# A change to a kernel

A Trainium2 kernel in Tile. Each change is traced through the code before it is run; then its result is given, and at the end why.

## The inputs

From the reference program:

~~~python
D_MODEL = 1024
BATCH = 1
SEQ = 1024
DEPTH = 1
CHUNK = 64
Q_BLOCK = 128
MIX_WIDTH = D_MODEL
RW_HEADS = 8
RW_HEAD_DIM = 64
RW_WIDTH = RW_HEADS * RW_HEAD_DIM
RW_DECAY_LORA = 64
RW_AAA_LORA = 64
RW_GATE_LORA = 128
RW_GN_EPS = 64e-5
MLA_HEADS = 4
MLA_NOPE_DIM = 64
MLA_ROPE_DIM = 32
MLA_V_DIM = 64
MLA_QK_DIM = MLA_NOPE_DIM + MLA_ROPE_DIM
MLA_Q_RANK = 256
MLA_KV_RANK = 128
MLA_WIDTH = MLA_HEADS * MLA_V_DIM
ROPE_THETA = 10000.0
SB_HEADS = 4
SB_HEAD_DIM = 64
SB_WIDTH = SB_HEADS * SB_HEAD_DIM
FFN_HIDDEN = -(-8 * D_MODEL // (3 * 256)) * 256
NORM_EPS = 1e-6
NEG_INF = -1e30
RW_SPLITS = (RW_WIDTH, RW_WIDTH, RW_WIDTH, RW_DECAY_LORA, RW_AAA_LORA, RW_GATE_LORA)
RW_COLS = sum(RW_SPLITS)
REST_SPLITS = (MLA_Q_RANK, MLA_KV_RANK, MLA_ROPE_DIM, SB_WIDTH, SB_WIDTH, SB_WIDTH)
IN_COLS = RW_COLS + sum(REST_SPLITS)
kernel_name = "hybrid_rwkv7_mla_stickbreak_trunk"
~~~

The reference program's inputs, by name, type and shape:

~~~text
x: float32 [1, 1024, 1024]
positions: int32 [1, 1024]
attn_norm_g: float32 [1, 1024]
w_in: float32 [1, 1024, 2976]
rw_shift_mu: float32 [1, 1792]
rw_w_up: float32 [1, 64, 512]
rw_w0: float32 [1, 512]
rw_a_up: float32 [1, 64, 512]
rw_a0: float32 [1, 512]
rw_g_up: float32 [1, 128, 512]
rw_k_k: float32 [1, 512]
rw_k_a: float32 [1, 512]
rw_r_k: float32 [1, 8, 64]
rw_ln_g: float32 [1, 512]
rw_ln_b: float32 [1, 512]
mla_cq_norm_g: float32 [1, 256]
mla_ckv_norm_g: float32 [1, 128]
mla_w_uq: float32 [1, 256, 384]
mla_w_ukv: float32 [1, 128, 512]
mla_q_norm_g: float32 [1, 96]
mla_k_norm_g: float32 [1, 96]
w_o: float32 [1, 1024, 1024]
ffn_norm_g: float32 [1, 1024]
ffn_w_gate: float32 [1, 1024, 2816]
ffn_w_up: float32 [1, 1024, 2816]
ffn_w_down: float32 [1, 2816, 1024]
~~~

## The kernel

This version passes the check below. Parts that the changes do not touch are left out, as marked.

~~~python
import math
from contextlib import ExitStack
import concourse.bass as bass
import concourse.tile as tile
from concourse import mybir
from concourse.masks import make_identity
from concourse._compat import with_exitstack
F32 = mybir.dt.float32
F32R = mybir.dt.float32r
BF16 = mybir.dt.bfloat16
I32 = mybir.dt.int32
AF = mybir.ActivationFunctionType
# ... lines 13 to 16 left out
P = 128
T = 1024
D = 1024
NT = T // P
ND = D // P
HALF = 512
L = 64
NCH = T // L
RWW = 512
RWH = 8
# ... lines 27 to 29 left out
C_CQ, C_CKV, C_KR, C_SQ, C_SK, C_SV = 1792, 2048, 2176, 2208, 2464, 2720
# ... lines 31 to 39 left out
def _two_pi_pieces(n, bits):
    out, rest, scale = [], 2 * math.pi, 2.0 ** (bits - 3)
    for _ in range(n):
# ... lines 43 to 48 left out
def trunk_kernel(ctx: ExitStack, tc: tile.TileContext, a: dict, out: bass.AP):
# ... lines 50 to 52 left out
    wp_cm = tc.tile_pool(name="wp", bufs=2, reuse_waits="tile")
    wp = wp_cm.__enter__()
    dr = ctx.enter_context(tc.tile_pool(name="dr", bufs=1, space=DRAM))
    psum = {}
    def psum_pool(name, **tags):
        if "cm" in psum:
            psum["cm"].__exit__(None, None, None)
        psum["cm"] = tc.tile_pool(name=name, bufs=1, space=PSUM, reuse_waits="tile")
        psum["pool"] = psum["cm"].__enter__()
        psum["tags"] = tags
    def bank(name, tag="b"):
        return psum["pool"].tile([P, HALF], F32, tag=tag, bufs=psum["tags"][tag], name=name)
    psum_pool("ps_a", b=8)
    def raw(ap):
        return ap.bitcast(F32)
# ... lines 68 to 70 left out
    def tt(eng, o, x, y, op):
        eng.tensor_tensor(o, x, y, op=op)
    use_ln_exp()
    bias_n = cp.tile([P, 6], F32, name="bias_n")
    ident = cp.tile([P, P], F32, name="ident")
    make_identity(nc, ident)
    for i, v in enumerate((1e-6, 1e-12, math.pi / 2, 1.0, 0.0)):
        nc.gpsimd.memset(bias_n[:, i : i + 1], v)
    EPS6, EPS12, HPI, one_c, zero_c = (bias_n[:, i : i + 1] for i in range(5))
    gB = cp.tile([P, D], F32, tag="gB", name="gB_attn")
    nc.gpsimd.dma_start(gB, a["attn_norm_g"][0].partition_broadcast(P))
    posi = cp.tile([P, NT], I32, name="posi")
    cosT = cp.tile([P, NT, 16], F32, name="cosT")
    sinT = cp.tile([P, NT, 16], F32, name="sinT")
    kr = cp.tile([P, NT, 32], F32, name="kr")
    vec = cp.tile([P, N_ROWS], F32, name="vec")
    omu = cp.tile([P, 14], F32, name="omu")
    oka = cp.tile([P, 4], F32, name="oka")
    nwa = cp.tile([P, 8], F32, name="nwa")
    def vcol(r):
        return vec[:, r : r + 1]
    d_a = dr.tile([RWH, NCH, L, L], F32, name="d_a")
    d_ch = dr.tile([NCH, P, 4 * RWW], F32, name="d_ch")
    d_lt = d_ch[:, :, 0 : 2 * RWW].rearrange("c p (h t) -> c p h t", h=RWH)
    d_rx = d_ch[:, :, 2 * RWW : 3 * RWW].rearrange("c p (h t) -> c p h t", h=RWH)
    d_bk = d_ch[:, :, 3 * RWW : 4 * RWW]
    d_v = dr.tile([T, RWW], F32, name="d_v")
    d_pl = dr.tile([RWW, NCH], F32, name="d_pl")
    d_x1t = dr.tile([RWH * NCH, L // 2, L // 2], F32, name="d_x1t")
    d_bv = dr.tile([4, P, T], F32, name="d_bv")
    d_sg = dr.tile([2, P, T], F32, name="d_sg")
    d_sq = dr.tile([4, P, T], F32, name="d_sq")
    d_sk = dr.tile([4, P, T], F32, name="d_sk")
    d_sv = dr.tile([4, T, P], F32, name="d_sv")
    d_mq = dr.tile([4, 2, 96, T], F32, name="d_mq")
    d_mk = dr.tile([4, 2, 96, T], F32, name="d_mk")
    d_mv = dr.tile([4, T, P], F32, name="d_mv")
    d_x1 = dr.tile([T, D], F32, name="d_x1")
    d_h = dr.tile([FFN, T], F32, name="d_h")
    def x8(name):
        return xp.tile([P, 4, HALF], F32R, tag="x8", bufs=8, name=name)
    def norm_transpose(pool, xt, gB, dsts, tb, tagp, bufs=2):
        xs = pool.tile([P, D], F32, tag="xs", bufs=bufs, name=f"xs{tagp}{tb}")
        ss = pool.tile([P, 2], F32, tag="ss", bufs=2, name=f"ss{tagp}{tb}")
        nc.scalar.activation(xs, xt, AF.Square, accum_out=ss[:, 0:1])
        nc.scalar.activation(ss[:, 1:2], ss[:, 0:1], AF.Ln, scale=1.0 / D, bias=EPS6)
        nc.scalar.activation(ss[:, 1:2], ss[:, 1:2], AF.Exp, scale=-0.5)
        nc.vector.scalar_tensor_tensor(xs, xt, ss[:, 1:2], gB, op0=ALU.mult, op1=ALU.mult)
        o = (tb % 4) * P
        for g in range(2):
            pp = bank(f"ptr{tagp}{tb}_{g}")
# ... lines 122 to 125 left out
            nc.scalar.activation(h[:, :, o : o + P], pv, AF.Copy)
            tt(nc.vector, l[:, :, o : o + P], pv, raw(h[:, :, o : o + P]), ALU.subtract)
    WMAX = 4 * 288
    def wtiles(name, n):
        r = wp.tile([P, WMAX], F32, tag="wr", bufs=3, name=f"wr_{name}")
        h = wp.tile([P, WMAX], F32R, tag="wh", bufs=2, name=f"wh_{name}")
        l = wp.tile([P, WMAX], F32R, tag="wl", bufs=2, name=f"wl_{name}")
        return r[:, 0:n], h[:, 0:n], l[:, 0:n]
    def wsplit(r, h, l):
        nc.scalar.activation(h, r, AF.Copy)
        tt(nc.gpsimd, l, r, raw(h), ALU.subtract)
# ... lines 137 to 149 left out
    def in_half(w, hf, name):
        o = bank(f"ip_{name}{hf}")
# ... lines 152 to 160 left out
        if name not in begun:
            begin_cols(c0, name)
        w, o = begun.pop(name)
        return [o, in_half(w, 1, name)]
    with tc.tile_pool(name="p0", bufs=2, reuse_waits="tile") as p0:
        xin = []
        for tb in range(NT):
            xt = p0.tile([P, D], F32, tag="xin", bufs=NT, name=f"xin{tb}")
            (nc.sync if tb % 2 == 0 else nc.scalar).dma_start(xt, a["x"][0, tb * P : (tb + 1) * P, :])
            xin.append(xt)
            if tb == 3:
                w_first = in_weights(12 * P, "wdad")
        def row_vectors():
            rows = p0.tile([N_ROWS, P], F32, name="rows")
            for r0, n, nm in ((R_MU, 14, "rw_shift_mu"), (R_W0, 4, "rw_w0"), (R_A0, 4, "rw_a0"), (R_KK, 4, "rw_k_k"),
                              (R_KA, 4, "rw_k_a"), (R_LNG, 4, "rw_ln_g"), (R_LNB, 4, "rw_ln_b"), (R_CQ, 2, "mla_cq_norm_g"),
                              (R_CKV, 1, "mla_ckv_norm_g")):
                nc.gpsimd.dma_start(rows[r0 : r0 + n, :], a[nm].rearrange("o (r c) -> (o r) c", c=P))
            nc.gpsimd.dma_start(rows[R_RK : R_RK + 4, :], a["rw_r_k"].rearrange("o (r e) c -> (o r) (e c)", e=2))
            pt = bank("pt_vec")
            nc.tensor.transpose(pt[:, 0:N_ROWS], rows, ident[0:N_ROWS, 0:N_ROWS])
            nc.vector.tensor_copy(vec, pt[:, 0:N_ROWS])
            nc.vector.tensor_scalar(omu, vec[:, R_MU : R_MU + 14], -1.0, 1.0, op0=ALU.mult, op1=ALU.add)
            nc.vector.tensor_scalar(oka, vec[:, R_KA : R_KA + 4], -1.0, 1.0, op0=ALU.mult, op1=ALU.add)
            nc.vector.tensor_scalar_mul(nwa, vec[:, R_W0 : R_W0 + 8], -1.0)
        for tb in range(NT):
            norm_transpose(p0, xin[tb], gB, xT[tb // 4], tb, "a", 4)
# ... lines 188 to 201 left out
    def shifted(dst, os_, cb):
        for hf in range(2):
            o, d_ = os_[hf], dst[hf]
            nc.scalar.activation(d_, o, AF.Copy, scale=omu[:, cb : cb + 1])
            if hf == 0:
                nc.vector.tensor_scalar_mul(car[:, cb : cb + 1], o[:, HALF - 1 : HALF], vcol(R_MU + cb))
            else:
                tt(nc.vector, d_[:, 0:1], d_[:, 0:1], car[:, cb : cb + 1], ALU.add)
            nc.vector.scalar_tensor_tensor(d_[:, 1:HALF], o[:, 0 : HALF - 1], vcol(R_MU + cb), d_[:, 1:HALF],
                                           op0=ALU.mult, op1=ALU.add)
    sp_cm = tc.tile_pool(name="sp", bufs=1)
    sp = sp_cm.__enter__()
    def stg(name, dt=F32R):
        return sp.tile([P, T], dt, tag="stg", bufs=4, name=name)
# ... lines 216 to 228 left out
    def kv_rows(kvw, tb):
        o = bank(f"kv{tb}")
        hf, s_ = tb // 4, slice((tb % 4) * P, (tb % 4) * P + P)
# ... lines 232 to 234 left out
        nc.scalar.activation(kr[:, tb, :], o[:, 0:32], AF.Copy)
        vhl = rows_vhl(sp, f"svhl{tb}")
        ov = o[:, 32:288].rearrange("p (h d) -> p h d", h=4)
        nc.scalar.activation(vhl[:, :, 0, :], ov, AF.Copy)
        tt(nc.vector, vhl[:, :, 1, :], ov, raw(vhl[:, :, 0, :]), ALU.subtract)
        nc.sync.dma_start(d_sv[:, tb * P : (tb + 1) * P, :].rearrange("h t d -> t h d"), raw(vhl).rearrange("p h s d -> p h (s d)"))
    def sb_block(c0, dst, blk, nm):
        os_ = inproj_cols(c0 + blk * P, f"{nm}{blk}")
        h, l = stg(f"sth{nm}{blk}"), stg(f"stl{nm}{blk}")
        for hf in range(2):
            ts_ = slice(hf * HALF, (hf + 1) * HALF)
            nc.scalar.activation(h[:, ts_], os_[hf], AF.Copy)
            tt(nc.vector, l[:, ts_], os_[hf], raw(h[:, ts_]), ALU.subtract)
        for e in range(2):
            nc.sync.dma_start(dst[2 * blk + e, 0:64, :], raw(h)[e * 64 : e * 64 + 64, :])
            nc.sync.dma_start(dst[2 * blk + e, 64:128, :], raw(l)[e * 64 : e * 64 + 64, :])
    with tc.tile_pool(name="qa", bufs=1) as qa:
# ... lines 252 to 256 left out
        nc.vector.scalar_tensor_tensor(cent, onesblk, -1.0 / 64, ident, op0=ALU.mult, op1=ALU.add)
# ... lines 258 to 263 left out
        rst = qa.tile([P, 8, 65], F32, name="rst")
        nc.gpsimd.memset(rst, 1.0)
        nc.gpsimd.memset(rst[:, :, 0:1], 0.0)
        sge = [qa.tile([P, 8, 65], F32, name=f"sge{i}") for i in range(2)]
        for t_ in sge:
            nc.gpsimd.memset(t_[:, :, 0:1], 0.0)
        plt = qa.tile([P, 4, NCH], F32, name="plt")
        lor = wp.tile([P, WMAX], F32, tag="wr", bufs=3, name="lor")[:, 0:RWW]
        nc.gpsimd.dma_start(lor[0:64, :], a["rw_w_up"][0])
        nc.gpsimd.dma_start(lor[64:128, :], a["rw_a_up"][0])
        lorh = qa.tile([P, RWW], F32R, name="lorh")
        lorl = qa.tile([P, RWW], F32R, name="lorl")
        wsplit(lor, lorh, lorl)
        wah = qa.tile([P, T], F32R, name="wah")
        wal = qa.tile([P, T], F32R, name="wal")
        def h2(name, tag, bufs=1):
            return qa.tile([P, HALF], F32, tag=tag, bufs=bufs, name=name)
        def ch8(ap):
            return ap.rearrange("p (c t) -> p c t", t=L)
        def wdad():
# ... lines 284 to 286 left out
            for hf in range(2):
                ts_ = slice(hf * HALF, (hf + 1) * HALF)
                nc.scalar.activation(wa[hf][0:64, :], wa[hf][0:64, :], AF.Tanh)
                nc.scalar.activation(wah[:, ts_], wa[hf], AF.Copy)
                tt(nc.vector, wal[:, ts_], wa[hf], raw(wah[:, ts_]), ALU.subtract)
            use_ln_exp()
        def lora(pr, hf, e, name):
            o = bank(name)
            rs, cs, ts_ = slice(e * 64, e * 64 + 64), slice(pr * P, pr * P + P), slice(hf * HALF, (hf + 1) * HALF)
            mm3(o, lorh[rs, cs], lorl[rs, cs], wah[rs, ts_], wal[rs, ts_], True, True)
            return o
        KRV = [[None] * 3 for _ in range(4)]
# ... lines 299 to 303 left out
        tmp = {}
        def sigmoid3(dst, o, bias, t_):
            nc.scalar.activation(t_, o, AF.Exp, scale=-1.0, bias=bias)
            nc.scalar.activation(t_, t_, AF.Ln, bias=one_c)
            nc.scalar.activation(dst, ch8(t_) if len(dst.shape) == 3 else t_, AF.Exp, scale=-1.0)
        def s1(pr, hf):
            n = f"{pr}_{hf}"
# ... lines 311 to 317 left out
            av = h2(f"av{n}", "av", 2)
            sigmoid3(av, oa, nwa[:, 4 + pr : 5 + pr], av)
            cs = qa.tile([P, 8, 65], F32, tag="cs", name=f"cs{n}")
            nc.vector.tensor_tensor_scan(cs.rearrange("p c t -> p (c t)"), rst.rearrange("p c t -> p (c t)"),
                                         sg.rearrange("p c t -> p (c t)"), 0.0, op0=ALU.mult, op1=ALU.add)
            Pe = qa.tile([P, 8, 65], F32, tag="Pe", bufs=2, name=f"Pe{n}")
            nc.scalar.activation(Pe, cs, AF.Exp, scale=-KAPPA)
            iP = h2(f"iP{n}", "iP", 2)
            nc.scalar.activation(ch8(iP), cs[:, :, 1:65], AF.Exp, scale=KAPPA)
            nc.gpsimd.tensor_copy(plt[:, pr, hf * 8 : hf * 8 + 8], Pe[:, :, 64])
            tmp[n] = (sq, av, Pe, iP)
        def s2(pr, hf):
            n = f"{pr}_{hf}"
            sq, av, Pe, iP = tmp[n]
            k_, r_ = KRV[pr][0][hf], KRV[pr][1][hf]
            oss = bank(f"ss{n}")
# ... lines 334 to 339 left out
            AR = qa.tile([P, 8, 2, L], F32, tag="AR", bufs=2, name=f"AR{n}")
            BK = qa.tile([P, 8, 2, L], F32, tag="BK", bufs=2, name=f"BK{n}")
            nc.vector.scalar_tensor_tensor(AR[:, :, 0, :], ch8(kkn), -1.0, Pe[:, :, 0:64], op0=ALU.mult, op1=ALU.mult)
            tt(nc.gpsimd, AR[:, :, 1, :], ch8(r_), Pe[:, :, 1:65], ALU.mult)
            tt(nc.vector, kkn, kkn, av, ALU.mult)
            tt(nc.vector, BK[:, :, 0, :], ch8(kkn), ch8(iP), ALU.mult)
            nc.vector.tensor_scalar(av, av, vcol(R_KA + pr), oka[:, pr : pr + 1], op0=ALU.mult, op1=ALU.add)
            tt(nc.vector, av, av, k_, ALU.mult)
            tt(nc.vector, BK[:, :, 1, :], ch8(av), ch8(iP), ALU.mult)
            nc.vector.scalar_tensor_tensor(av, av, vcol(R_RK + pr), r_, op0=ALU.mult, op1=ALU.mult)
            for e in range(2):
                cs_, rows_ = slice(hf * 8, hf * 8 + 8), slice(e * 64, e * 64 + 64)
                nc.sync.dma_start(d_lt[cs_, 0:64, 2 * pr + e, 0:64].rearrange("c k t -> k c t"), AR[rows_, :, 0, :])
                nc.sync.dma_start(d_rx[cs_, 0:64, 2 * pr + e, :].rearrange("c k t -> k c t"), AR[rows_, :, 1, :])
            tmp[n] = (AR, BK, av)
        def s3(pr, hf):
            n = f"{pr}_{hf}"
            AR, BK, rk = tmp[n]
            v_ = KRV[pr][2][hf]
            for q in range(2):
                c0 = hf * 8 + q * 4
                for e in range(2):
                    rows_ = slice(e * 64, e * 64 + 64)
                    og = bank(f"g{n}_{e}{q}")
                    for c in range(4):
                        nc.tensor.matmul(og[:, c * P : (c + 1) * P], BK[rows_, q * 4 + c].rearrange("p a t -> p (a t)"),
                                         AR[rows_, q * 4 + c].rearrange("p a t -> p (a t)"), start=True, stop=True)
                    gs = qa.tile([P, 4, P], F32, tag="gs", bufs=2, name=f"gs{n}_{e}{q}")
                    tt(nc.vector, gs, og.rearrange("p (c t) -> p c t", c=4), gmask[:, None, :].to_broadcast([P, 4, P]), ALU.mult)
# ... lines 369 to 372 left out
            tt(nc.vector, BKv, BKv, plt[:, pr, hf * 8 : hf * 8 + 8][:, :, None].to_broadcast([P, 8, 2 * L]), ALU.mult)
            ov = bank(f"vt{n}")
            for j in range(4):
                nc.tensor.matmul(ov[:, j * P : (j + 1) * P], v_[:, j * P : (j + 1) * P], cent, start=True, stop=True)
            st = qa.tile([P, 4, P], F32, tag="st", bufs=2, name=f"vs{n}")
            nc.scalar.activation(st, ov.rearrange("p (c t) -> p c t", c=4), AF.Copy)
            nc.sync.dma_start(d_v[hf * HALF : (hf + 1) * HALF, pr * P : (pr + 1) * P].rearrange("(j s) d -> s j d", s=P), st)
            ob = bank(f"bo{n}")
# ... lines 381 to 383 left out
            for q in range(2):
                c0 = hf * 8 + q * 4
                ot = bank(f"bkt{n}_{q}")
                for c in range(4):
                    nc.tensor.transpose(ot[:, c * P : (c + 1) * P], BKv[:, q * 4 + c], ident)
                st = qa.tile([P, 4, P], F32, tag="st", bufs=2, name=f"bks{n}_{q}")
                nc.scalar.activation(st, ot.rearrange("p (c t) -> p c t", c=4), AF.Copy)
                nc.sync.dma_start(d_bk[c0 : c0 + 4, :, pr * P : (pr + 1) * P].rearrange("c s d -> s c d"), st)
            if hf == 1:
                nc.sync.dma_start(d_pl[pr * P : (pr + 1) * P, :], plt[:, pr, :])
        def rotary():
            nc.gpsimd.dma_start(posi, a["positions"][0].rearrange("(b p) -> p b", p=P))
            ivf = qa.tile([P, 16], F32, name="ivf")
            for i, f in enumerate(INV_FREQ):
                nc.gpsimd.memset(ivf[:, i : i + 1], f)
            posf = qa.tile([P, NT], F32, name="posf")
            nc.vector.tensor_copy(posf, posi)
            ang, kq = cosT, sinT
            tt(nc.vector, ang, posf[:, :, None].to_broadcast([P, NT, 16]), ivf[:, None, :].to_broadcast([P, NT, 16]), ALU.mult)
            MAGIC = 1.5 * 2.0 ** 23
            for pieces in (_two_pi_pieces(9, 3), _two_pi_pieces(2, 20)):
                nc.vector.tensor_scalar(kq, ang, 1.0 / (2 * math.pi), MAGIC, op0=ALU.mult, op1=ALU.add)
                nc.vector.tensor_scalar_add(kq, kq, -MAGIC)
                for c in pieces:
                    nc.vector.scalar_tensor_tensor(ang, kq, -c, ang, op0=ALU.mult, op1=ALU.add)
# ... lines 409 to 414 left out
        for pr in range(4):
# ... lines 416 to 429 left out
        for tb in range(4):
            kv_rows(kvw, tb)
        s3(3, 0)
        s2(3, 1)
        for tb in range(4, 8):
# ... lines 435 to 441 stand in the diff
        while us > 0:
            if side:
                c = next(side[0], None)
                if c is None:
                    side.pop()
# ... lines 447 to 452 left out
    def bg_inproj(c0, name, consume):
        wh, wl = in_weights(c0, name)
        for hf in range(2):
            o = bank(f"ip_{name}{hf}")
            for d in range(ND):
                mm3(o, wh[:, d, :], wl[:, d, :], xT[hf][0][d // 4][:, d % 4, :], xT[hf][1][d // 4][:, d % 4, :],
                    d == 0, d == ND - 1)
                if d < ND - 1:
                    yield 0.65
            consume(hf, o)
            yield 0.65
    def bg_sb(c0, dst, blk, nm):
        h, l = stg(f"sth{nm}{blk}"), stg(f"stl{nm}{blk}")
        def consume(hf, o):
            ts_ = slice(hf * HALF, (hf + 1) * HALF)
            nc.scalar.activation(h[:, ts_], o, AF.Copy)
            tt(nc.vector, l[:, ts_], o, raw(h[:, ts_]), ALU.subtract)
        yield from bg_inproj(c0 + blk * P, f"{nm}{blk}", consume)
        for e in range(2):
            nc.sync.dma_start(dst[2 * blk + e, 0:64, :], raw(h)[e * 64 : e * 64 + 64, :])
            nc.sync.dma_start(dst[2 * blk + e, 64:128, :], raw(l)[e * 64 : e * 64 + 64, :])
    HB = L // 2
# ... lines 475 to 477 left out
    left, fin = {}, {}
    def pool_left(key, name):
        left[key + "_cm"] = tc.tile_pool(name=name, bufs=1, reuse_waits="tile")
        left[key] = left[key + "_cm"].__enter__()
        return left[key]
    def pool_close(key):
        left[key + "_cm"].__exit__(None, None, None)
    qo = pool_left("qo", "qo")
    qb = pool_left("qb", "qb")
    TT = qi.tile([P, 2, HB, HB], F32, name="TT")
    XB = qi.tile([P, 2, HB, HB], F32, name="XB")
    zb = cp.tile([P, D], F32, tag="gB", name="zb")[0:HB, 0 : NCH * HB].rearrange("p (c t) -> p c t", t=HB)
    nc.gpsimd.memset(zb, 0.0)
    nc.gpsimd.memset(XB, 0.0)
    for b in range(2):
        for h in range(RWH):
            nc.sync.dma_start(TT[h * NCH : (h + 1) * NCH, b], d_a[h, :, b * HB : (b + 1) * HB, b * HB : (b + 1) * HB])
        nc.gpsimd.memset(XB[:, b].rearrange("p a b -> p (a b)")[:, 0 : HB * HB : HB + 1], 1.0)
    def inverse_steps(j0, j1):
        for j in range(j0, j1, -1):
            w = HB - j
            tms = [qi.tile([P, 256], F32, tag=f"TM{b}", bufs=1, name=f"TM{b}_{j}")[:, 0 : j * w].rearrange("p (a b) -> p a b", b=w)
                   for b in range(2)]
            for b in range(2):
                tt(nc.vector, tms[b], TT[:, b, 0:j, j][:, :, None].to_broadcast([P, j, w]),
                   XB[:, b, j, j:HB][:, None, :].to_broadcast([P, j, w]), ALU.mult)
            for b in range(2):
                tt(nc.vector, XB[:, b, 0:j, j:HB], XB[:, b, 0:j, j:HB], tms[b], ALU.add)
    def inverse_out():
# ... lines 507 to 509 left out
        for b in range(2):
            r0, r1 = b * HB, (b + 1) * HB
            for h in range(RWH):
                nc.sync.dma_start(d_rx[:, L + r0 : L + r1, h, r0:r1], XB[h * NCH : (h + 1) * NCH, b])
    for h in range(RWH):
        nc.sync.dma_start(d_rx[:, L + HB : 2 * L, h, 0:HB].rearrange("n a b -> a n b"), zb)
    hb = {(tag, g): qi.tile([P, NCH, HB], F32, name=f"{tag}{g}") for tag in ("a21", "x11", "x22", "mgr", "mgm") for g in range(2)}
    def hb_rows(tag, h):
        return hb[tag, h // 4][h % 4 * HB : (h % 4 + 1) * HB]
    def merge_loads():
        for h in range(RWH):
            nc.sync.dma_start(hb_rows("x11", h), d_x1t[h * NCH : (h + 1) * NCH].rearrange("n a b -> a n b"))
            nc.sync.dma_start(hb_rows("x22", h), d_rx[:, L + HB : 2 * L, h, HB:L].rearrange("n a b -> a n b"))
    def merge_a(h):
        a21, x11, r = (hb_rows(tag, h) for tag in ("a21", "x11", "mgr"))
        o = bank(f"mga{h}", "cu")
        for c in range(NCH):
            nc.tensor.matmul(o[0:HB, c * HB : (c + 1) * HB], a21[:, c, :], x11[:, c, :], start=True, stop=True)
# ... lines 528 to 534 stand in the diff
        nc.sync.dma_start(d_rx[:, L : L + HB, h, HB:L].rearrange("n a b -> a n b"), m)
    uqh = qb.tile([P, 2, 384], F32R, name="uqh")
    uql = qb.tile([P, 2, 384], F32R, name="uql")
    ukvh = qb.tile([P, 512], F32R, name="ukvh")
    ukvl = qb.tile([P, 512], F32R, name="ukvl")
    g32 = qb.tile([P, 2, 32], F32, name="g32")
    gcol = qb.tile([P, 2], F32, name="gcol")
    def mla_weights():
        uq = wp.tile([P, WMAX], F32, tag="wr", bufs=3, name="uq")[:, 0:768]
        nc.sync.dma_start(uq.rearrange("p (d c) -> p d c", d=2), a["mla_w_uq"][0].rearrange("(d p) c -> p d c", p=P))
        wsplit(uq, uqh.rearrange("p d c -> p (d c)"), uql.rearrange("p d c -> p (d c)"))
        ukv = wp.tile([P, WMAX], F32, tag="wr", bufs=3, name="ukv")[:, 0:512]
# ... lines 547 to 549 left out
        for i, nm in enumerate(("mla_q_norm_g", "mla_k_norm_g")):
            nc.sync.dma_start(g32[:, i, :], a[nm][0, 64:96].partition_broadcast(P))
            nc.sync.dma_start(gcol[0:64, i : i + 1], a[nm][:, 0:64].rearrange("o c -> c o"))
    lat = {}
    def bg_latent(c0, gr, name, i):
        if i == 0:
            h, l = stg(f"cth{name}"), stg(f"ctl{name}")
        else:
            h, l = (qb.tile([P, T], F32R, tag=f"lat{q}", bufs=1, name=f"ct{q}{name}") for q in range(2))
        s = qb.tile([P, T], F32, tag="cts", bufs=2, name=f"cts{name}")
        def consume(hf, o):
            ts_ = slice(hf * HALF, (hf + 1) * HALF)
            nc.scalar.activation(h[:, ts_], o, AF.Copy, scale=vcol(gr))
            nc.vector.scalar_tensor_tensor(l[:, ts_], o, vcol(gr), raw(h[:, ts_]), op0=ALU.mult, op1=ALU.subtract)
            nc.scalar.activation(s[:, ts_], o, AF.Square)
        yield from bg_inproj(c0, name, consume)
        lat[name] = (h, l, s)
    def latent_rstd(sqs, n, name):
        o = bank(f"lr{name}")
        for tb in range(NT):
# ... lines 570 to 575 left out
    def head_norm(X, gi, nm, q):
# ... lines 577 to 581 left out
        nc.vector.tensor_reduce(rs_, sq, op=ALU.add, axis=AX.X)
# ... lines 583 to 591 left out
        tt(nc.gpsimd, x1, tm[0], tm[1], ALU.subtract)
        tt(nc.gpsimd, x2, tm[2], tm[3], ALU.add)
    def head_out(X, gi, dst, nm, q, h0):
        o = bank(f"tq{nm}{q}{h0}")
# ... lines 596 to 601 left out
        nc.scalar.activation(t_[:, :, 0], ov, AF.Copy, scale=gcol[0:96, gi : gi + 1])
        nc.vector.scalar_tensor_tensor(t_[:, :, 1], ov, gcol[0:96, gi : gi + 1], raw(t_[:, :, 0]), op0=ALU.mult, op1=ALU.subtract)
        nc.sync.dma_start(dst[h0 : h0 + 2, :, :, q * NQ * P : (q + 1) * NQ * P].rearrange("h s d t -> d (h s) t"),
                          raw(t_).rearrange("p h s t -> p (h s) t"))
    def q_up(q):
        X = qb.tile([P, NQ, 4, 96], F32, tag="QK", bufs=2, name=f"Q{q}")
        for j in range(NQ):
            tb = q * NQ + j
            s_ = slice(tb * P, (tb + 1) * P)
            o = bank(f"uq{tb}")
            for i in range(2):
                ch, cl, _ = lat[f"cq{i}"]
                mm3(o[:, 0:384], ch[:, s_], cl[:, s_], uqh[:, i, :], uql[:, i, :], i == 0, i == 1)
            nc.scalar.activation(X[:, j].rearrange("p h d -> p (h d)"), o[:, 0:384], AF.Copy, scale=lat["rq"][:, tb : tb + 1])
        head_norm(X, 0, "q", q)
        return X
    def kv_up(q):
        X = qb.tile([P, NQ, 4, 96], F32, tag="QK", bufs=2, name=f"Kt{q}")
        ch, cl, _ = lat["ckv"]
        rk = lat["rkv"]
        for j in range(NQ):
            tb = q * NQ + j
            s_ = slice(tb * P, (tb + 1) * P)
            o = bank(f"ukv{tb}")
            mm3(o, ch[:, s_], cl[:, s_], ukvh, ukvl, True, True)
            ov = o.rearrange("p (h d) -> p h d", h=4)
            nc.scalar.activation(X[:, j, :, 0:64], ov[:, :, 0:64], AF.Copy, scale=rk[:, tb : tb + 1])
            nc.gpsimd.tensor_copy(X[:, j, :, 64:96], kr[:, tb, :][:, None, :].to_broadcast([P, 4, 32]))
            vhl = rows_vhl(qb, f"mvhl{tb}")
            nc.scalar.activation(vhl[:, :, 0, :], ov[:, :, 64:128], AF.Copy, scale=rk[:, tb : tb + 1])
            nc.vector.scalar_tensor_tensor(vhl[:, :, 1, :], ov[:, :, 64:128], rk[:, tb : tb + 1], raw(vhl[:, :, 0, :]),
                                           op0=ALU.mult, op1=ALU.subtract)
            nc.sync.dma_start(d_mv[:, tb * P : (tb + 1) * P, :].rearrange("h t d -> t h d"),
                              raw(vhl).rearrange("p h s d -> p h (s d)"))
# ... lines 636 to 638 left out
    def gd_in(hf, o):
        if hf == 0:
            g_ = qb.tile([P, T], F32, tag="cts", bufs=2, name="gds")
            gds.extend((g_[:, 0:HALF], g_[:, HALF:T]))
        nc.scalar.activation(gds[hf], o, AF.Copy, scale=omu[:, 13:14])
        if hf == 0:
            nc.vector.tensor_scalar_mul(car[:, 13:14], o[:, HALF - 1 : HALF], vcol(R_MU + 13))
        else:
            tt(nc.vector, gds[1][:, 0:1], gds[1][:, 0:1], car[:, 13:14], ALU.add)
        nc.vector.scalar_tensor_tensor(gds[hf][:, 1:HALF], o[:, 0 : HALF - 1], vcol(R_MU + 13), gds[hf][:, 1:HALF],
                                       op0=ALU.mult, op1=ALU.add)
    def gd_out():
        gdh, gdl = stg("gdh"), stg("gdl")
        for hf in range(2):
            ts_ = slice(hf * HALF, (hf + 1) * HALF)
# ... lines 654 to 657 left out
        nc.sync.dma_start(d_sg[0], raw(gdh))
        nc.sync.dma_start(d_sg[1], raw(gdl))
    def bg_project():
        yield from bg_sb(C_SK, d_sk, 0, "sk")
        mla_weights()
        for i in range(2):
            yield from bg_latent(C_CQ + i * P, R_CQ + i, f"cq{i}", i)
        latent_rstd([lat[f"cq{i}"][2] for i in range(2)], 256, "q")
        xs = []
        for q in range(2):
            xs.append(q_up(q))
            yield 2.0
        yield from bg_sb(C_SQ, d_sq, 1, "sq")
        for q in range(2):
            for h0 in (0, 2):
                head_out(xs[q], 0, d_mq, "q", q, h0)
                yield 0.45
            xs.append(q_up(q + 2))
            yield 2.0
        yield from bg_latent(C_CKV, R_CKV, "ckv", 1)
        for q in range(2, 4):
# ... lines 679 to 685 stand in the diff
        for q in range(2):
            xs.append(kv_up(q))
            yield 1.3
        yield from bg_inproj(13 * P, "gd", gd_in)
# ... lines 690 to 695 stand in the diff
            if q < 2:
                xs.append(kv_up(q + 2))
                yield 1.3
    mix = [[[None, None] for s in range(2)] for hf in range(2)]
    def background():
        yield from bg_project()
# ... lines 702 to 704 left out
        for g in (1, 0):
            for hf in range(2):
                for s in range(2):
                    mix[hf][s][g] = x8(f"mix{hf}{s}{g}")
        pool_left("qc", "qc")
        pool_left("qe", "qe")
        fin["cm"] = tc.tile_pool(name="qs", bufs=1, side="right", reuse_waits="tile")
        qs = fin["qs"] = fin["cm"].__enter__()
        gup = wp.tile([P, WMAX], F32, tag="wr", bufs=3, name="gup")[:, 0:RWW]
        nc.sync.dma_start(gup, a["rw_g_up"][0])
        fin["g"] = [qs.tile([P, RWW], F32R, name=f"gup{x}") for x in "hl"]
        wsplit(gup, *fin["g"])
        yield from bg_attend()
    def av_tasks(W, vt, j, name, dst, e):
        nb = 2 * j + 2
        st = {}
        def transposes(g):
            o = bank(f"wt{name}{g}")
            last = g == nb // 2 - 1
            for sb in range(2):
                for i in range(2):
                    if 2 * g + sb <= 2 * j + i:
                        nc.tensor.transpose(o[:, (sb * 2 + i) * P : (sb * 2 + i + 1) * P],
                                            W[i][:, (2 * g + sb) * P : (2 * g + sb + 1) * P], ident)
            wh = left["qc"].tile([P, HALF], F32R, tag="t2", bufs=5, name=f"wth{name}{g}")
            wl = left["qc"].tile([P, HALF], F32R, tag="t2", bufs=5, name=f"wtl{name}{g}")
            for lo, hi in (((0, 256), (384, 512)) if last else ((0, 512),)):
                nc.scalar.activation(wh[:, lo:hi], o[:, lo:hi], AF.Copy)
                tt(nc.vector, wl[:, lo:hi], o[:, lo:hi], raw(wh[:, lo:hi]), ALU.subtract)
            st[g] = (wh, wl)
            return 0.43
# ... lines 736 to 742 stand in the diff
            if last:
                nc.tensor.matmul(acc, v0, wh[:, 0:256], start=True, stop=False)
                nc.tensor.matmul(acc[:, P:256], v1, wh[:, 384:512], start=False, stop=False)
                nc.tensor.matmul(acc[:, P:256], v1, wl[:, 384:512], start=False, stop=False)
                nc.tensor.matmul(acc, v0, wl[:, 0:256], start=False, stop=g == 0)
            else:
                for v, lo in ((v0, 0), (v1, 256)):
                    nc.tensor.matmul(acc, v, wh[:, lo : lo + 256], start=False, stop=False)
                    nc.tensor.matmul(acc, v, wl[:, lo : lo + 256], start=False, stop=g == 0 and lo > 0)
# ... lines 752 to 758 stand in the diff
        for k, g in enumerate(gs_):
            tasks.append(lambda g=g: transposes(g))
            if k:
# ... lines 762 to 773 stand in the diff
        return [(k0, min(n, k0 + HALF)) for k0 in range(0, n, HALF)]
    def sb_weights(h, i, tl, W):
        QS, KH, KL = tl
        n = (i + 1) * P
        qs = QS[:, i * P : (i + 1) * P]
        st, w, C = big(f"st{h}_{i}"), big(f"w{h}_{i}"), big(f"C{h}_{i}")
        for k0, k1 in spans(n):
            z = bank(f"z{h}_{i}_{k0}")[:, 0 : k1 - k0]
# ... lines 782 to 785 left out
            nc.scalar.activation(st[:, k0:k1], z, AF.Sigmoid, scale=-SB_SCALE)
            nc.scalar.activation(w[:, k0:k1], z, AF.Sigmoid, scale=SB_SCALE)
        nc.gpsimd.memset(C[:, n : n + 1], 1.0)
        nc.vector.tensor_tensor_scan(C[:, n - 1 :: -1], st[:, n - 1 :: -1], zero_c.to_broadcast([P, n]), 1.0,
                                     op0=ALU.mult, op1=ALU.add)
        tt(nc.gpsimd if i in SB_POOL else nc.vector, w[:, 0:n], w[:, 0:n], C[:, 1 : n + 1], ALU.mult)
        W.append(w)
        return n * 0.00085
    def mla_weights_of(h, i, tl, W):
        qh, ql, kh, kl = tl
        n = (i + 1) * P
        qs = slice(i * P, (i + 1) * P)
        mx = left["qc"].tile([P, 8], F32, tag="mx", bufs=4, name=f"mx{h}_{i}")
        w = big(f"mw{h}_{i}")
        zs = []
        for q, (k0, k1) in enumerate(spans(n)):
            z = bank(f"m{h}_{i}_{k0}")[:, 0 : k1 - k0]
# ... lines 803 to 814 left out
        if len(zs) == 2:
            tt(nc.vector, mx[:, 4:5], mx[:, 4:5], mx[:, 5:6], ALU.add)
# ... lines 817 to 819 left out
        else:
            nc.scalar.activation(w[:, 0:n], w[:, 0:n], AF.Copy, scale=mx[:, 6:7])
        W.append(w)
        return n * 0.00127
    def head_tile(odd, i, name):
        if odd:
            if i == 3:
                return cp.tile([P, T], F32R, tag="gB", name=name)
            return wp.tile([P, WMAX], F32R, tag="wr", bufs=3, name=name)[:, 0:T]
        return wp.tile([P, WMAX], F32R, tag="wh" if i < 2 else "wl", bufs=2, name=name)[:, 0:T]
    loaded = {}
    def head_load(H):
        if H in loaded or H > 7:
            return
        h = H % 4
        if H < 4:
            tl = [head_tile(H % 2, i, f"sqk{H}{i}") for i in range(3)]
            nc.sync.dma_start(raw(tl[0]), d_sq[h])
            for t_, lo in ((tl[1], 0), (tl[2], 64)):
                for r0 in (0, 64):
                    nc.sync.dma_start(raw(t_)[r0 : r0 + 64, :], d_sk[h, lo : lo + 64, :])
        else:
            tl = [head_tile(H % 2, i, f"mqk{H}{i}") for i in range(4)]
            for i, t_ in enumerate(tl):
                nc.sync.dma_start(raw(t_)[0:96, :], (d_mq, d_mk)[i // 2][h, i % 2])
            tl = [t_[0:96] for t_ in tl]
        loaded[H] = tl
    values = {}
    def head_values(H):
        if H not in values and H < 8:
            vt = values[H] = left["qc"].tile([P, NT, P], F32R, tag="vt", bufs=2, name=f"vt{H}")
# ... lines 851 to 860 stand in the diff
                head_load(H + 1)
                head_values(H + 1)
            tl, vt = loaded[H], values[H]
# ... lines 864 to 871 stand in the diff
            k = -(-len(prev) // (len(tasks) + 1))
            for t_ in tasks:
                yield t_()
                for p_ in prev[:k]:
                    yield p_()
                prev = prev[k:]
            for p_ in prev:
                yield p_()
            if fin:
                fin()
            prev, fin = later(), done
# ... lines 883 to 889 stand in the diff
    for j0 in range(HB - 1, 0, -6):
        inverse_steps(j0, max(j0 - 6, 0))
        fill(FILL_INV)
    for h in range(RWH):
        nc.sync.dma_start(hb_rows("a21", h), d_a[h, :, 0:HB, HB:L].rearrange("c s t -> s c t"))
    inverse_out()
    merge_loads()
    fill(FILL_OUT)
    for h in range(RWH):
        merge_a(h)
        fill(FILL_MG)
        if h:
            merge_b(h - 1)
            fill(FILL_MG / 2)
    merge_b(RWH - 1)
    fill(FILL_END)
    qi_cm.__exit__(None, None, None)
    qr_cm = tc.tile_pool(name="qr", bufs=1, side="right", reuse_waits="tile")
    qr = qr_cm.__enter__()
    PL = qr.tile([64, RWH, NCH], F32, name="PL")
    nc.sync.dma_start(PL, d_pl.rearrange("(h k) c -> k h c", k=64))
    yn4 = [None] * 4
    def chain_loads(c):
        CT = qr.tile([P, 4 * RWW], F32, tag="CT", bufs=2, name=f"CT{c}")
        SU = qr.tile([P, 2, RWW], F32, tag="SU", bufs=2, name=f"SU{c}")
        nc.scalar.dma_start(CT, d_ch[c])
        nc.scalar.dma_start(SU[64:128], d_v[c * L : (c + 1) * L, :][:, None, :].to_broadcast([L, 2, RWW]))
        return CT, SU
    state = {}
    def chain_step(c):
        if c == 0:
            state["n"] = chain_loads(0)
            nc.vector.memset(state["n"][1][0:64, 0, :], 0.0)
        CT, SU = state["n"]
        Lt, RX = (CT[:, i * RWW : 2 * RWW + i // 2 * RWW].rearrange("p (h t) -> p h t", h=RWH) for i in (0, 2))
        BKt, S, U = CT[:, 3 * RWW : 4 * RWW], SU[:, 0], SU[:, 1]
        hs = [slice(h * 64, h * 64 + 64) for h in range(RWH)]
        o = bank(f"u0_{c}", "cu")
        for h in range(RWH):
            nc.tensor.matmul(o[0:64, hs[h]], Lt[:, h, 0:64], S[:, hs[h]], start=True, stop=True)
        u0 = qr.tile([P, RWW], F32, tag="u0", bufs=1, name=f"u0s{c}")[64:128]
        nc.scalar.activation(u0, o[0:64, :], AF.Copy)
        nxt = chain_loads(c + 1) if c + 1 < NCH else None
        if nxt is not None:
            PS = qr.tile([64, RWW], F32, tag="PS", bufs=1, name=f"PS{c}")
            tt(nc.gpsimd, PS.rearrange("k (h v) -> k h v", h=RWH), S[0:64].rearrange("k (h v) -> k h v", h=RWH),
               PL[:, :, c : c + 1].to_broadcast([64, RWH, 64]), ALU.mult)
        fill(FILL)
        o = bank(f"u_{c}", "cu")
        for h in range(RWH):
            nc.tensor.matmul(o[0:64, hs[h]], RX[64:128, h, :], u0[:, hs[h]], start=True, stop=True)
        nc.scalar.activation(U[0:64, :], o[0:64, :], AF.Copy)
        fill(FILL)
        if nxt is not None:
            o = bank(f"s_{c}", "cu")
            for h in range(RWH):
                nc.tensor.matmul(o[0:64, hs[h]], BKt[:, hs[h]], U[:, hs[h]], start=True, stop=True)
            tt(nc.vector, nxt[1][0:64, 0, :], o[0:64, :], PS, ALU.add)
        if c % 2 == 0:
            state["y"] = bank(f"y_{c}", "cy")
        y = state["y"]
        r0 = (c % 2) * 64
        for h in range(RWH):
            nc.tensor.matmul(y[r0 : r0 + 64, hs[h]], Lt[:, h, 64:128], U[:, hs[h]], start=True, stop=False)
            nc.tensor.matmul(y[r0 : r0 + 64, hs[h]], RX[0:64, h, :], S[0:64, hs[h]], start=False, stop=True)
# ... lines 955 to 959 left out
        fill(FILL)
# ... lines 961 to 963 left out
    def group_rows(tb, y):
        while side:
            fill(0.1)
        yn = qr.tile([P, RWW], F32, tag="yn", bufs=4, name=f"yn{tb}")
        nc.scalar.activation(yn, y, AF.Copy)
        sq = qr.tile([P, HALF], F32, tag="gq", bufs=1, name=f"gnq{tb}")
        nc.scalar.activation(sq, y, AF.Square)
        if tb % 4 == 0:
            gnv["v"] = qr.tile([P, 4, RWH], F32, tag="gnv", bufs=2, name=f"gnv{tb}")
        nc.vector.tensor_reduce(gnv["v"][:, tb % 4, :], sq.rearrange("p (h v) -> p h v", h=RWH), op=ALU.add, axis=AX.X)
        yn4[tb % 4] = yn
    def rsqrt(x, y, t):
        nc.vector.tensor_scalar(y.bitcast(I32), x.bitcast(I32), 1, None, op0=ALU.logical_shift_right)
        nc.vector.tensor_scalar(y.bitcast(I32), y.bitcast(I32), -1.0, float(0x5F3759DF), op0=ALU.mult, op1=ALU.add)
        for _ in range(3):
            tt(nc.vector, t, y, y, ALU.mult)
            nc.vector.scalar_tensor_tensor(t, t, -0.5, x, op0=ALU.mult, op1=ALU.mult)
            nc.vector.scalar_tensor_tensor(y, t, 1.5, y, op0=ALU.add, op1=ALU.mult)
    def rw_finish(hf, yn4, gv):
        while mix[0][0][0] is None:
            next(back["gen"])
        qs, (guph, gupl) = fin["qs"], fin["g"]
        ts_ = slice(hf * HALF, (hf + 1) * HALF)
        v = gv.rearrange("p a b -> p (a b)")
        rs_, tq = (qr.tile([P, 32], F32, tag=f"gnr{i}", bufs=2, name=f"gnr{i}{hf}") for i in range(2))
        nc.vector.tensor_scalar(v, v, 1.0 / 64, 64e-5, op0=ALU.mult, op1=ALU.add)
        rsqrt(v, rs_, tq)
        for j in range(4):
            yv = yn4[j].rearrange("p (h v) -> p h v", h=RWH)
            tt(nc.vector, yv, yv, rs_[:, j * 8 : (j + 1) * 8][:, :, None].to_broadcast([P, RWH, 64]), ALU.mult)
        yield 0.5
        sg = qs.tile([P, 2, HALF], F32R, tag="sg", bufs=1, name=f"sg{hf}")
        yts = [f2(f"yt{hf}{pr}") for pr in range(4)]
        for pr in range(4):
            nc.scalar.dma_start(yts[pr], d_bv[pr, :, ts_])
        nc.scalar.dma_start(raw(sg), d_sg[:, :, ts_].rearrange("s p t -> p s t"))
# ... lines 1000 to 1010 stand in the diff
            nc.scalar.activation(h, yt, AF.Copy)
            tt(nc.gpsimd, l, yt, raw(h), ALU.subtract)
            yield 1.4
    for c in range(NCH):
        chain_step(c)
    for _ in side.pop():
# ... lines 1017 to 1033 left out
    wo0 = wo_load(qd, 0, lambda d: wp.tile([P, WMAX], F32, tag="wr", bufs=3, name=f"wor0{d}")[:, 0 : 2 * HALF])
    fill(1000)
    pool_close("qe")
    pool_close("qc")
    wp_cm.__exit__(None, None, None)
    psum_pool("ps_c", b=8)
    gB2 = cp.tile([P, D], F32, tag="gB", name="gB_ffn")
    nc.sync.dma_start(gB2, a["ffn_norm_g"][0].partition_broadcast(P))
# ... lines 1042 to 1046 left out
    A11, A12 = [[None, None] for _ in range(2)]
# ... lines 1048 to 1053 left out
    def split512(src, name):
        h, l = (left["qw"].tile([P, HALF], F32R, tag="bw", bufs=12, name=f"{x}_{name}") for x in "hl")
        hv, lv = (t_.rearrange("p (d c) -> p d c", d=src.shape[1]) if len(src.shape) == 3 else t_ for t_ in (h, l))
        nc.scalar.activation(hv, src, AF.Copy)
        tt(nc.gpsimd, lv, src, raw(hv), ALU.subtract)
        return h, l
    def pair_weights(wn, jj):
# ... lines 1061 to 1065 left out
        def T(i):
            if i not in Ts:
                x, y = {1: lambda: (B[0][1], B[0][0]), 2: lambda: (B[1][1], T(1)), 3: lambda: (B[1][1], B[0][1]),
                        4: lambda: (B[1][0], T(2))}[i]()
                t_ = left["qw"].tile([P, 4, P], F32, tag="ts", bufs=3, name=f"T{i}{wn}{jj}")
                tt(nc.vector, t_, x, y, ALU.subtract)
                Ts[i] = t_
            return Ts[i]
        def get(p):
            src = {1: lambda: B[0][0], 2: lambda: B[1][0], 3: lambda: B[1][1], 4: lambda: T(4), 5: lambda: T(1),
                   6: lambda: T(2), 7: lambda: T(3)}[p]()
            return split512(src, f"{wn}{jj}_{p}")
        return get
    def staged(name):
        return left["qw"].tile([P, HALF], F32, tag="cc", bufs=3, name=name)
    def seven(wn, jj, order, dst):
# ... lines 1082 to 1084 left out
        for p in order:
            h, l = (t_.rearrange("p (d c) -> p d c", d=4) for t_ in get(p))
            xh, xl = operand[p]
            o = M[p] = bank(f"P{p}{n}")
            for d in range(4):
                mm3(o, h[:, d, :], l[:, d, :], xh[:, d, :], xl[:, d, :], d == 0, d == 3)
            yield
            if p == 1:
                c1 = staged(f"c1{n}")
                nc.scalar.activation(c1, o, AF.Copy)
            elif p == 2:
                tt(nc.vector, dst[0][0], c1, o, ALU.add)
            elif p == 6:
                tt(nc.vector, c1, c1, o, ALU.add)
# ... lines 1099 to 1105 left out
    with tc.tile_pool(name="q5", bufs=1, reuse_waits="tile") as q5:
# ... lines 1107 to 1176 left out
    with tc.tile_pool(name="q6", bufs=1, reuse_waits="tile") as q6:
# ... lines 1178 to 1216 left out
        for hf in range(2):
            acc = [[bank(f"fd{hf}{tb}{nh}") for nh in range(2)] for tb in range(4)]
# ... lines 1219 to 1269 left out
~~~

## The check

Each version is built for the chip and then run in the instruction-level simulator with its race detector on. The run must end, and the outputs must be finite and agree with the reference within bounds. A version can fail by a data race, a semaphore race, a deadlock, NaN or inf, wrong values, a read of memory that it has not written, or a refusal by the build. The simulator fills memory that was never written with NaN and refuses most reads of bytes that still belong to an earlier tile. Tile gives a tile its slot at its first write; tiles of one tag take their slots in the order in which the code first writes them, while other ready work may be reordered; a deadlock over slots is found when the kernel is built.

## Change 1, to the kernel above

~~~diff
--- before.py
+++ after.py
@@ -435,7 +435,7 @@
             kv_rows(kvw, tb)
         s3(3, 1)
         sb_block(C_SQ, d_sq, 0, "sq")
-    psum_pool("ps_b", b=5, cu=2, cy=1)
+    psum_pool("ps_b", b=5, av=1, cu=1, cy=1)
     back = {"gen": iter(())}
     side = []
     def fill(us):
@@ -528,7 +528,7 @@
         nc.scalar.activation(r.rearrange("p c t -> p (c t)"), o[0:HB, :], AF.Copy)
     def merge_b(h):
         r, x22, m = (hb_rows(tag, h) for tag in ("mgr", "x22", "mgm"))
-        o = bank(f"mgb{h}", "cu")
+        o = bank(f"mgb{h}", "av")
         for c in range(NCH):
             nc.tensor.matmul(o[0:HB, c * HB : (c + 1) * HB], r[:, c, :], x22[:, c, :], start=True, stop=True)
         nc.scalar.activation(m.rearrange("p c t -> p (c t)"), o[0:HB, :], AF.Copy)
@@ -679,7 +679,6 @@
             for h0 in (0, 2):
                 head_out(xs[q], 0, d_mq, "q", q, h0)
                 yield 0.45
-        yield from bg_sb(C_SK, d_sk, 1, "sk")
         latent_rstd([lat["ckv"][2]], 128, "kv")
         yield 0.5
         xs = []
@@ -690,6 +689,8 @@
         gd_out()
         head_load(0)
         for q in range(4):
+            if q == 2:
+                yield from bg_sb(C_SK, d_sk, 1, "sk")
             for h0 in (0, 2):
                 head_out(xs[q], 1, d_mk, "k", q, h0)
                 yield 0.45
@@ -736,7 +737,7 @@
         def products(g):
             last = g == nb // 2 - 1
             if last:
-                st["acc"] = bank(f"av{name}")[:, 0:256]
+                st["acc"] = bank(f"av{name}", "av")[:, 0:256]
             acc = st["acc"]
             wh, wl = st.pop(g)
             v0, v1 = vt[:, 2 * g, :], vt[:, 2 * g + 1, :]
@@ -752,7 +753,7 @@
             if g == 0:
                 tmp = left["qc"].tile([64, 256], F32, tag="avt", bufs=2, name=f"avt{name}")
                 nc.scalar.activation(tmp, acc[64:128, :], AF.Copy)
-                tt(nc.vector, dst[e * 64 : e * 64 + 64, 2 * j * P : 2 * j * P + 256], acc[0:64, :], tmp, ALU.add)
+                tt(nc.vector, dst[e * 64 : e * 64 + 64], acc[0:64, :], tmp, ALU.add)
             return 0.43
         gs_ = list(range(nb // 2 - 1, -1, -1))
         tasks = []
@@ -762,12 +763,13 @@
                 tasks.append(lambda g=gs_[k - 1]: products(g))
         tasks.append(lambda: products(0))
         return tasks
-    def mix_out(y, blk, j):
-        hf, cs = j // 2, slice(j % 2 * 256, j % 2 * 256 + 256)
-        h, l = mix[hf][0][1][:, blk, cs], mix[hf][1][1][:, blk, cs]
-        ys = y[:, j * 256 : (j + 1) * 256]
-        nc.scalar.activation(h, ys, AF.Copy)
-        tt(nc.gpsimd, l, ys, raw(h), ALU.subtract)
+    def mixed_rows(blk, j):
+        return raw(mix[j // 2][1][1][:, blk, j % 2 * 256 : j % 2 * 256 + 256])
+    def mix_out(blk, j):
+        cs = slice(j % 2 * 256, j % 2 * 256 + 256)
+        h, l, y = mix[j // 2][0][1][:, blk, cs], mix[j // 2][1][1][:, blk, cs], mixed_rows(blk, j)
+        nc.scalar.activation(h, y, AF.Copy)
+        tt(nc.gpsimd, l, y, raw(h), ALU.subtract)
     def big(name):
         return left["qe"].tile([P, T + 1], F32, tag="big", bufs=5, name=name)
     def spans(n):
@@ -851,10 +853,7 @@
             nc.sync.dma_start(raw(vt), (d_sv, d_mv)[H // 4][H % 4].rearrange("(b p) d -> p b d", p=P))
     def units():
         order = [(H, j) for H in range(6) for j in range(4)] + [(6, 0), (6, 1), (7, 0), (7, 1), (6, 2), (7, 2), (6, 3), (7, 3)]
-        y = None
         for H, j in order:
-            if H % 2 == 0 and j == 0:
-                y = left["qc"].tile([P, T], F32, tag="y", bufs=2, name=f"y{H}")
             head_load(H)
             head_values(H)
             if j == (1 if H == 6 else 2):
@@ -864,8 +863,8 @@
             W, blk, e = [], 2 - 2 * (H // 4) + H % 4 // 2, H % 2
             f = sb_weights if H < 4 else mla_weights_of
             yield ([lambda i=i: f(H % 4, i, tl, W) for i in (2 * j, 2 * j + 1)],
-                   lambda W=W, vt=vt, j=j, H=H, y=y, e=e: av_tasks(W, vt, j, f"{H}_{j}", y, e),
-                   (lambda y=y, blk=blk, j=j: mix_out(y, blk, j)) if e else None)
+                   lambda W=W, vt=vt, j=j, H=H, blk=blk, e=e: av_tasks(W, vt, j, f"{H}_{j}", mixed_rows(blk, j), e),
+                   (lambda blk=blk, j=j: mix_out(blk, j)) if e else None)
     def bg_attend():
         prev, fin = [], None
         for tasks, later, done in units():
@@ -883,7 +882,7 @@
         for p_ in prev:
             yield p_()
         fin()
-    FILL_INV, FILL_OUT, FILL_MG, FILL_END, FILL = 6, 14, 2, 0, 2.1
+    FILL_INV, FILL_OUT, FILL_MG, FILL_END, FILL = 6, 10, 1, 0, 2.4
     SB_POOL, MLA_POOL = (1, 3, 5), (0, 2, 4, 6)
     back["gen"] = background()
     fill(2)
@@ -1000,11 +999,11 @@
         yield 0.5
         for pr in range(4):
             cs, yt = slice(pr * P, (pr + 1) * P), yts[pr]
-            o = bank(f"yt{hf}{pr}")
+            o = bank(f"yt{hf}{pr}", "cu")
             for j in range(4):
                 nc.tensor.transpose(o[:, j * P : (j + 1) * P], yn4[j][:, cs], ident)
             nc.vector.scalar_tensor_tensor(yt, o, vcol(R_LNG + pr), yt, op0=ALU.mult, op1=ALU.add)
-            og = bank(f"gg{hf}{pr}")
+            og = bank(f"gg{hf}{pr}", "cu")
             mm3(og, guph[:, cs], gupl[:, cs], sg[:, 0], sg[:, 1], True, True)
             nc.vector.scalar_tensor_tensor(yt, yt, vcol(R_LNB + pr), og, op0=ALU.add, op1=ALU.mult)
             h, l = mix[hf][0][0][:, pr, :], mix[hf][1][0][:, pr, :]
~~~

### Trace

1. The hunks in order.
- `psum_pool("ps_b", ...)`: `cu` goes from 2 to 1, and a new tag `av=1` appears.
- `merge_b`: its bank moves from `cu` to `av`.
- `bg_project`: `bg_sb(C_SK, d_sk, 1, "sk")` leaves its place before `latent_rstd(... "kv")`.
- The same call returns inside the last `for q in range(4)` at `q == 2`, after `head_load(0)`.
- `products`: `acc` moves from tag `b` to `av`, and the result is written to `dst[e*64 : e*64+64]`, a 256-column view.
- `mix_out`/`mixed_rows`: the `y` tile is dropped, and rows are staged in the low-part `mix` tile.
- `units`: `y` is removed and the lambdas pass `mixed_rows(blk, j)`.
- The fill constants change: `FILL_OUT` 10, `FILL_MG` 1, `FILL` 2.4.
- `rw_finish`: banks `yt` and `gg` move from `b` to `cu`.

2. PSUM space. 5+1+1+1 = 8 banks of [128, 512] fp32, which is 2 KiB per partition each. The Trainium skill (PSUM) gives eight such banks, so the pool fits. The names passed to `bank` are `b`, `cu`, `av` and `cy`, and all have a count.

3. `cu` with one slot in the chain. For c = 0, `u0_0` is written by eight matmuls and read by `nc.scalar.activation(u0, o[0:64, :], AF.Copy)`. Then `u_0` is written and read into `U`, and `s_0` is written and read by the vector add. Each tile's last reader comes before the next `cu` tile is asked for. A middle step such as c = 8 is the same, and c = 15 has no `s` bank. In `rw_finish`, `o` is read into `yt` before `og` is written, and `og` is read before the next `pr`. No `yield` stands between those accesses, so a chain step cannot enter between them. One slot suffices.

4. `av` shared by `merge_b` and `acc`. Could an `acc` be open while `merge_b` wants the slot? Budget up to the end of the merges: `fill(2)`, six inverse groups (31, 25, 19, 13, 7, 1) at 6 = 36, then 10, then 8×1 + 7×0.5 = 11.5, for a total of 59.5. Printed cost of `bg_project`: each `bg_inproj` is 16×0.65 = 10.4. `sk0` and two latents give 31.2, two `q_up` yields give 35.2, `sq1` gives 45.6, the two-trip loop adds 5.8 for 51.4, and `ckv` reaches 61.8. The background is still far from attention when the merges end. Within attention, `bg_attend` drains all of `prev` before taking the next `later()`, so two `acc` tiles never overlap. This one closes.

5. The output rows. `mixed_rows(blk, j)` is [128, 256]. For e = 0 rows 0–63 are written, and for e = 1 rows 64–127. `acc[0:64]` and `tmp` are 256 columns wide, so shapes agree. `mix_out` runs only for odd H, after both halves: for H = 6/7 the order puts (6, j) before (7, j) for every j. The high part `h` is a separate tile. The gpsimd subtraction reads `y` and `raw(h)` and writes `l` over `y`, element on element in the same partitions, all in SBUF. The `mix` tiles are created before `bg_attend`, so the handles exist. Nothing is unwritten there.

6. The moved projection: data. `d_sk[2]` and `d_sk[3]` are written by `sk1`, and `head_load(2)` is later, first asked for at H = 1, j = 2. Heads 0 and 1 read `d_sk[0]` and `d_sk[1]`, written by `sk0`. The order of data is sound.

7. The moved projection: slots. `bg_inproj` begins with `wh, wl = in_weights(c0, name)`. The body of `in_weights` is left out. The printed allocator for split weights in pool `wp` is `wtiles`, with `tag="wh", bufs=2` and `tag="wl", bufs=2`. Before the moved call stands `head_load(0)`. For H = 0 it builds `[head_tile(0, i, ...) for i in range(3)]`, and `head_tile` with even H returns `wp.tile(... tag="wh" if i < 2 else "wl", bufs=2 ...)`. So `sqk00` and `sqk01` take both `wh` slots, and `sqk02` takes one `wl` slot.
   - `wh` sequence near the end: `ckv`, `gd`, `sqk00` (slot of `ckv`), `sqk01` (slot of `gd`), then `wh` for `sk1`, which needs the slot of `sqk00` or `sqk01`.
   - In the earlier order `sk1` preceded `gd` and `head_load(0)`, and no projection followed the load.

8. Can `sqk00` be released before `sk1` needs it? `tl[0]` is `QS` in `sb_weights`. It is read as `qs = QS[:, i*P:(i+1)*P]` for i = 0 through 7, all traced in `bg_attend`, after `bg_project` finishes. Its release waits on all those reads. `sqk01` (`KH`) is unpacked for the same units.

9. Can those later reads be pulled ahead of the stalled split? Their scores go to `z = bank(f"z{h}_{i}_{k0}")`, tag `b`. `sk1`'s own `o = bank(f"ip_{name}{hf}")` is also tag `b` and comes earlier in code order, as do the `tq` banks for q = 2 and 3. First writes within a tag follow code order, so `z0_0_0` cannot be written until `ip_sk10` has been. `ip_sk10` is first written by `mm3(o, wh[:, d, :], ...)`, which needs the split weights in the `wh` slot. The cycle is: `wh` of `sk1` → release of `sqk00` or `sqk01` → `z` matmuls → first write of `ip_sk10` → `wh` of `sk1`. Free `b` banks do not break it, since the order, not the count, holds `z` back. The first, middle and last score units are all behind it.

10. Could `sk1` come before the load on some schedule? `head_load(0)` is a direct call ahead of the `for q in range(4)` loop, and the `loaded` dictionary only stops repeats. The fill constants alter where the chain interleaves, not the order inside the generator. The cycle is present for any fill values.

11. Weighing. The bank retagging and the in-place staging close. The moved `sk1` projection asks for a third `wh` tile while head 0 holds both slots, with its readers behind `sk1`'s own PSUM bank. This does not depend on timing and would be found when the kernel is built. One unseen link is the body of `in_weights`, for which `wtiles` is the printed allocator in pool `wp`. The forecast is a slot deadlock.

Verdict before the run: it deadlocks (chance of passing: 5 in 100).

### Result

The version deadlocked.

~~~text
DeadlockException: Deadlock detected!
Tile sqk11_4327 (needed by I-4330, InstDMACopy from kernel.py::842) is waiting for a slot of tag 'wr' of pool 'wp' (bufs=3); all of that tag's slots are held by gup_4242, sqk10_4326, wr_sk1_4019.
Tile wh_sk1_4020 (needed by I-4023, InstActivation from kernel.py::135) is waiting for a slot of tag 'wh' of pool 'wp' (bufs=2); all of that tag's slots are held by sqk00_3885, sqk01_3886.
Tile CT10_5562 (needed by I-5564, InstDMACopy from kernel.py::914) is waiting for a slot of tag 'CT' of pool 'qr' (bufs=2); all of that tag's slots are held by CT8_5157, CT9_5377.
Tile SU10_5563 (needed by I-5565, InstDMACopy from kernel.py::915) is waiting for a slot of tag 'SU' of pool 'qr' (bufs=2); all of that tag's slots are held by SU8_5158, SU9_5378.
If the tiles on a line above must be live at the same time, raise bufs= for their tag or give some of them another tag.
  line 1265, in kernel: with _tile.TileContext(nc, schedule_with_timeline_sim=True) as tc:
~~~

## Trying a fix

Steps 7 to 9 found this: `wh_sk1_4020` waits for `wh` while `sqk00_3885` and `sqk01_3886` hold both slots. The `wr` line, with `wr_sk1_4019` among its holders, likely follows from it. A repair must place the `sk1` split before `head_load(0)`; moving only the load keeps the projection late.

~~~diff
--- before.py
+++ after.py
@@ -688,8 +688,8 @@
         yield from bg_inproj(13 * P, "gd", gd_in)
         gd_out()
-        head_load(0)
         for q in range(4):
             if q == 2:
                 yield from bg_sb(C_SK, d_sk, 1, "sk")
+                head_load(0)
             for h0 in (0, 2):
                 head_out(xs[q], 1, d_mk, "k", q, h0)
~~~

The `wh` order becomes `ckv`, `gd`, `sk1`, `sqk00`, `sqk01`: each projection tile can be released by matmuls that do not depend on head 0. No projection weights follow the load in `bg_project`, and head 0 is still loaded before attention. The `stg` tiles `gdh` and `gdl` plus the `sk1` pair make four, the tag's count. The remaining risk is a fault hidden so far in the single `cu` or `av` slot or in the staging through `mix`; all three trace cleanly. Chance of passing: 88 in 100.

The patched version was refused by the build.

~~~text
DOES NOT COMPILE: [INTERNAL_ERROR] [NCC_INLA001] Unhandled exception with message: === BIR verification failed ===
Reason: Instruction output is consumed by FP32r matmult I-7473 but is not rounded to FP32r
Instruction: I-4325
Opcode: TensorTensor
Instruction Source: (TensorTensor: I-4325)Source Kernel "kernel:"File "kernel.py",line 72
Output index: 0
Argument AP:
Access Pattern: [[2048,64],[1,256]]
Offset: 1024
Memory Location: {mix011_4226}@SB<0,81728>(128x8192)#Internal DebugInfo: <mix011_4226||[128, 4, 512]>
[cut]
~~~

### A second try, on top of the first

The slot deadlock is gone: the build now reaches verification, where a second fault shows that it hid. I-4325, a TensorTensor traced through `tt`, writes [64 partitions, 256 columns] into `mix011_4226`, and an FP32r matmul I-7473 reads that tile. That is the add in `products`, whose destination comes from `mixed_rows`: `raw(mix[j // 2][1][1]...)` is an F32 view of an F32R tile, so nothing rounds the output. The offset 1024 is 2 times 512, block 2 at `j` 0, rows 0 to 63. The change set it off by staging unrounded rows in the low part. Dropping `raw` would round them before the split and lose what `l` must hold. A repair can supply plain F32 storage: a [128, 256] tile per block and `j`. Both verifier messages beyond the first are cut off.

~~~diff
--- before.py
+++ after.py
@@ -764,6 +764,9 @@
         tasks.append(lambda: products(0))
         return tasks
+    staged_rows = {}
     def mixed_rows(blk, j):
-        return raw(mix[j // 2][1][1][:, blk, j % 2 * 256 : j % 2 * 256 + 256])
+        if (blk, j) not in staged_rows:
+            staged_rows[blk, j] = left["qc"].tile([P, 256], F32, tag="y", bufs=4, name=f"ym{blk}_{j}")
+        return staged_rows[blk, j]
     def mix_out(blk, j):
         cs = slice(j % 2 * 256, j % 2 * 256 + 256)
~~~

Only `mix_out` now writes the attention rows of `mix`, both parts through F32R outputs, as before the change. Four staged tiles are live at most: the four `j` of an even head, each read by `mix_out` of its odd head before the next pair writes that slot. They take 4 KiB per partition, against 8 KiB for the two `y` tiles that were dropped, so `qc` fits. The risk left is a numerical or race fault beyond the build. Chance of passing: 90 in 100.

The patched version passed the check.

The run confirms both repairs together on this check; the patched version was not run on a chip. It cures both faults, giving up only the earlier `head_load(0)` and the staging inside `mix`. No run tested the `cu`, `av` or fill hunks alone. "all three trace cleanly" was false for the staging, as the second run showed. "Both verifier messages beyond the first" is unsupported: one is printed. "A repair must place the `sk1` split before `head_load(0)`" is too strong: the deadlock message also offers more slots or another tag, which no run tried.

## Why change 1 failed

The first fault is decided by a rule in the check's text: tiles of one tag are first written in code order. Free `b` banks therefore do not help head 0. Before the change, `sk1` stood ahead of `gd` and `head_load(0)`, so its weights never waited for a tile whose readers came after it. That the bank order closes the cycle is likely, as the message names no bank.

The second fault has its own rule, from the build's verifier: the output of a TensorTensor, such as the staging add, that an FP32r matmul consumes must be rounded to FP32r. The `raw` view makes the staging add an F32 write. The verifier counts it as a producer, although `mix_out` later overwrites the same bytes with `l`, which is written through an F32R output. Before the change the unrounded sum went to the F32 tile `y`, which `mix_out` only read, and `mix` received nothing but F32R outputs.

On a chip. The build stops while the instructions are being ordered, so no program exists and nothing reaches a chip.

The trace in hindsight. Steps 7 to 9 decided the first fault, and the message bears out the slots and holders of step 7. Step 4's sums recount correctly (59.5 of fill against 61.8). Step 7 rested on the left-out body of `in_weights`; the message settles it by placing the waiting tile in pool `wp`. Step 9's bank order is not named by the message and stays likely.

Step 5 checked shapes, order and partitions of the staging but not the dtype of the write, and step 11 counted the staging as closed. The second run refuted that. The patched version passed with the single `cu` bank and the `av` bank in place, so nothing in that run speaks against steps 3 and 4. The trace also missed the `wr` knot around `sqk11`, a further line of the first message.

To carry over. When a projection is moved past a tile load that shares its weight tags, count the tag's slots in the new code order. Then ask whether the loaded tiles' readers need a PSUM tag whose next tile belongs to the moved work. When a tile that feeds FP32r matmuls is reused as scratch, check the output dtype of every compute write into that tile: here the staging add's F32 output was refused.
